# A change to a kernel

A Trainium2 kernel in raw Bass. Each change is traced through the code before it is run; then its result is given, and at the end why.

## The inputs

From the reference program:

~~~python
D_MODEL = 1024
BATCH = 1
SEQ = 256
DEPTH = 2
MEM_LEN = 256
EPS = 1e-6
CONV_A_WIDTH = D_MODEL // 2
CONV_A_KERNEL = 31
DIL_PATTERNS = ((128, 1), (512, 4), (2048, 16))
DIL_GROUPS = len(DIL_PATTERNS)
DIL_HEADS = 4
DIL_HEAD_DIM = 64
DIL_WIDTH = DIL_GROUPS * DIL_HEADS * DIL_HEAD_DIM
DIL_OUT = DIL_HEADS * DIL_HEAD_DIM
BLOCK = 128
SC_WIDTH = D_MODEL // 2
SC_KERNEL = 3
N_BRANCH = 3
OFF_A = 0
OFF_Q = OFF_A + 2 * CONV_A_WIDTH
OFF_K = OFF_Q + DIL_WIDTH
OFF_V = OFF_K + DIL_WIDTH
OFF_CB = OFF_V + DIL_WIDTH
OFF_CC = OFF_CB + SC_WIDTH
OFF_CH = OFF_CC + SC_WIDTH
OFF_G = OFF_CH + SC_WIDTH
N_IN = OFF_G + N_BRANCH * D_MODEL
XATTN_HEADS = 4
XATTN_HEAD_DIM = D_MODEL // XATTN_HEADS
D_FF = ((8 * D_MODEL // 3 + 255) // 256) * 256
N_EXPERTS = 8
TOP_K = 2
MOE_FF = 7 * D_MODEL // 2
N_DENSE = (DEPTH + 1) // 2
N_MOE = DEPTH // 2
kernel_name = "hybrid_conv_dilated_shortconv_moe_block"
_drawn_inputs = setup_inputs
def setup_inputs(seed: int = 0) -> dict:
    key = jax.random.key(seed)
    ks = iter(jax.random.split(key, 40))
    def nrm(shape, scale):
        return jax.random.normal(next(ks), shape, jnp.float32) * scale
    def gain(shape):
        return 1.0 + nrm(shape, 0.02)
    L = DEPTH
    return {
        "x": nrm((BATCH, SEQ, D_MODEL), 1.0),
        "mem": nrm((BATCH, MEM_LEN, D_MODEL), 1.0),
        "norm_mix_g": gain((L, D_MODEL)),
        "w_in": nrm((L, D_MODEL, N_IN), D_MODEL ** -0.5),
        "b_in": nrm((L, N_IN), 0.02),
        "a_conv_w": nrm((L, CONV_A_KERNEL, CONV_A_WIDTH), CONV_A_KERNEL ** -0.5),
        "a_conv_b": nrm((L, CONV_A_WIDTH), 0.02),
        "a_ln_g": gain((L, CONV_A_WIDTH)),
        "a_ln_b": nrm((L, CONV_A_WIDTH), 0.02),
        "a_w_out": nrm((L, CONV_A_WIDTH, D_MODEL), CONV_A_WIDTH ** -0.5),
        "b_w_out": nrm((L, DIL_OUT, D_MODEL), DIL_OUT ** -0.5),
        "c_conv_w": nrm((L, SC_KERNEL, SC_WIDTH), SC_KERNEL ** -0.5),
        "c_w_out": nrm((L, SC_WIDTH, D_MODEL), SC_WIDTH ** -0.5),
        "w_o": nrm((L, D_MODEL, D_MODEL), D_MODEL ** -0.5),
        "norm_x_g": gain((L, D_MODEL)),
        "norm_mem_g": gain((L, D_MODEL)),
        "xq_w": nrm((L, D_MODEL, D_MODEL), D_MODEL ** -0.5),
        "xk_w": nrm((L, D_MODEL, D_MODEL), D_MODEL ** -0.5),
        "xv_w": nrm((L, D_MODEL, D_MODEL), D_MODEL ** -0.5),
        "xo_w": nrm((L, D_MODEL, D_MODEL), D_MODEL ** -0.5),
        "norm_ffn_g": gain((L, D_MODEL)),
        "ffn_w1": nrm((N_DENSE, D_MODEL, D_FF), D_MODEL ** -0.5),
        "ffn_w3": nrm((N_DENSE, D_MODEL, D_FF), D_MODEL ** -0.5),
        "ffn_w2": nrm((N_DENSE, D_FF, D_MODEL), D_FF ** -0.5),
        "moe_router": nrm((N_MOE, D_MODEL, N_EXPERTS), D_MODEL ** -0.5),
        "moe_w1": nrm((N_MOE, N_EXPERTS, D_MODEL, MOE_FF), D_MODEL ** -0.5),
        "moe_w3": nrm((N_MOE, N_EXPERTS, D_MODEL, MOE_FF), D_MODEL ** -0.5),
        "moe_w2": nrm((N_MOE, N_EXPERTS, MOE_FF, D_MODEL), MOE_FF ** -0.5),
        "final_g": gain((D_MODEL,)),
    }
def setup_inputs(seed=0):
    import zlib
    import numpy as np
    out = dict(_drawn_inputs(seed))
    spreads = {}
    factors = {'a_ln_b': 2.807,
     'norm_x_g': 5.042,
     'norm_mem_g': 4.225,
     'final_g': 7.495,
     'norm_ffn_g': 3.41}
    for name, (base, spread) in spreads.items():
        noise = np.random.default_rng([zlib.crc32(name.encode()), seed]).standard_normal(out[name].shape)
        drawn = base * np.exp(spread * noise) if base else spread * noise
        out[name] = __import__('jax').numpy.asarray(drawn.astype(out[name].dtype))
    for name, factor in factors.items():
        out[name] = (out[name] * factor).astype(out[name].dtype)
    return out
~~~

## The kernel

This version passes the check below. Parts that the changes do not touch are left out, as marked.

~~~python
import concourse.bass as bass
from concourse import mybir
from contextlib import ExitStack
F32 = mybir.dt.float32
F32R = mybir.dt.float32r
BF16 = mybir.dt.bfloat16
U32 = mybir.dt.uint32
I32 = mybir.dt.int32
ALU = mybir.AluOpType
ACT = mybir.ActivationFunctionType
AX = mybir.AxisListType
P = 128
D = 1024
S = 256
DB = D // P
# ... lines 16 to 19 left out
AB = AW // P
KA, KC = 31, 3
GROUPS, HEADS, DH = 3, 4, 64
XH = 4
FF = 2816
FFB = FF // 256
NE, EFF = 8, 3584
FSTEPS = EFF // 512
SLOTS = 128
RAW, SPLIT = 6, 3
CW = 2048
NEG = -1e30
PLAN = [("agate", 0), ("aval", 0), ("agate", 1), ("aval", 1)]
# ... lines 33 to 38 left out
AT = {what: c for c, what in enumerate(PLAN)}
IN_BLOCK = {"aval": 0, "agate": 2, "q": 4, "k": 7, "v": 10, "cb": 13, "cc": 15, "ch": 17, "ga": 19, "gb": 23, "gc": 27}
C_FFN = len(PLAN)
# ... lines 42 to 48 left out
BASE = [0, 57 + 3 * FFB]
WT_BANK, XT_BANK, FINAL_BANK = (0, 1, 4, 5), (4, 5, 6, 1), (2, 3, 7, 0)
MOE = BASE[1] + 57
# ... lines 52 to 58 stand in the diff
    with ExitStack() as ctx:
        def sb(name, shape, dt=F32):
            return ctx.enter_context(nc.sbuf_tensor(name, shape, dt))
        def sem(name):
            return ctx.enter_context(nc.semaphore(name))
        raw = sb("raw", [P, RAW, CW])
        whi = sb("whi", [P, SPLIT, CW], F32R)
        wlo = sb("wlo", [P, SPLIT, CW], F32R)
        h_hl = sb("h_hl", [P, 2, DB, S], F32R)
        act_hl = sb("act_hl", [P, 4096], F32R)
        xT = sb("xT", [P, DB, S])
        memhat = sb("memhat", [P, DB, S])
        U = sb("U", [P, 14720])
        par = sb("par", [P, 4, P])
# ... lines 73 to 75 left out
        rstd = sb("rstd", [P, S])
        router = sb("router", [P, DB, NE])
        small = sb("small", [P, 36])
        bank = [ctx.enter_context(nc.psum_tensor(f"bank{i}", [P, 512], F32)) for i in range(8)]
# ... lines 80 to 89 left out
        def v(at, *shape):
            size = 1
            for s_ in shape:
                size *= s_
            ap = act_hl[:, at:at + size]
            return ap.rearrange("p (a b) -> p a b", a=shape[0]) if len(shape) == 2 else ap
        sq, hf = u(0, DB, S), u(2048, DB, S)
        qT, kT = u(0, 6, S), u(1536, 6, S)
        vtok = u(3072, TB, GROUPS * HEADS * DH)
        apad = u(4608, AB, KA - 1 + S)
        aacc, agate = u(5752, AB, S), u(5752, AB, S)
# ... lines 101 to 111 left out
        m_early = u(0, DB, S).bitcast(F32R)
        o_hi, o_lo = v(2048, 2, S), v(2560, 2, S)
        kx, qx = u(4096, DB, S), u(6144, DB, S)
        vx = u(8192, TB, D)
# ... lines 116 to 123 stand in the diff
        sel = u(6144, TB, NE, SLOTS)
        wsel = u(8448, TB, NE, SLOTS)
# ... lines 126 to 162 left out
        w_raw = [sem(f"w_raw{i}") for i in range(RAW)]
# ... lines 164 to 166 left out
        w_used = sem("w_used")
        in_par, in_x, in_mem, in_vb, in_rt = (sem(s_) for s_ in ("in_par", "in_x", "in_mem", "in_vb", "in_rt"))
# ... lines 169 to 172 left out
        x_ready = sem("x_ready")
# ... lines 174 to 177 left out
        ss_done = sem("ss_done")
        rt_ready = sem("rt_ready")
# ... lines 180 to 185 stand in the diff
        gated = sem("gated")
        pads = sem("pads")
# ... lines 188 to 190 left out
        ln_xc, ln_sq, ln_rt, ln_y = (sem(s_) for s_ in ("ln_xc", "ln_sq", "ln_rt", "ln_y"))
        a_f, a_hi_s, a_lo_s = sem("a_f"), sem("a_hi_s"), sem("a_lo_s")
        sc_done, mx_ready, pr_ready, pt_done, pT_ready, pv_done, o_ready = (
            sem(s_) for s_ in ("sc_done", "mx_ready", "pr_ready", "pt_done", "pT_ready", "pv_done", "o_ready"))
        oT_done, o_hi_s, o_lo_s = sem("oT_done"), sem("o_hi_s"), sem("o_lo_s")
        mg_hi_s, mg_lo_s = sem("mg_hi_s"), sem("mg_lo_s")
        xs_done, xm_ready, xp_ready, xn_ready, xpt_done, xpT_ready, xpv_done, xo_hi_s, xo_lo_s = (
            sem(s_) for s_ in ("xs_done", "xm_ready", "xp_ready", "xn_ready", "xpt_done", "xpT_ready",
                               "xpv_done", "xo_hi_s", "xo_lo_s"))
        z_ready = sem("z_ready")
        silu_s, g_s, g_hi_s, g_lo_s = sem("silu_s"), sem("g_s"), sem("g_hi_s"), sem("g_lo_s")
# ... lines 202 to 216 left out
        fo_done, fo_sq, fo_ms, fo_rt, fo_ready, out_sent = (
            sem(s_) for s_ in ("fo_done", "fo_sq", "fo_ms", "fo_rt", "fo_ready", "out_sent"))
# ... lines 219 to 221 left out
        def local(n):
            lay = int(n >= BASE[1])
            return lay, n - BASE[lay]
        def kind(n):
            return PLAN[local(n)[1]][0]
        def slot(n, r):
            return (n - EXTRAS * r) % RAW, (n - EXTRAS * r) // RAW + 1
        def landed(n):
            if EXTRA <= n < EXTRA + EXTRAS:
                return extra[n - EXTRA], w_extra[n - EXTRA], 16
            at, times = slot(n, int(n > EXTRA))
# ... lines 233 to 240 stand in the diff
                return x_ready, 12 * lay + (4 if kind(n) == "wo" else 8) + PLAN[c][1] + 1
            dense = [BASE[i] + k for i in range(LAYERS) for k in range(C_FFN) if PLAN[k][0] not in ("wo", "xo")]
            mine = by_vector(n)
            return (out_dve if mine else out_act), sum(1 for m in dense if m <= n and by_vector(m) == mine)
# ... lines 245 to 248 left out
        def _(sp):
            def load(at, src, wait=None, words=CW):
                if wait is not None:
                    sp.wait_ge(lo_ready, wait)
                sp.dma_start(raw[:, at, 0:words], src[:, 0:words]).then_inc(w_raw[at], 16)
# ... lines 254 to 333 left out
        def _(gp):
# ... lines 335 to 339 left out
            gp.affine_select(out=ident[:], in_=ident[:], compare_op=ALU.not_equal, fill=1.0, base=0,
                             pattern=[[-1, P]], channel_multiplier=1).then_inc(const, 1)
# ... lines 342 to 348 stand in the diff
                gp.memset(cpad[:, :, 0:KC - 1], 0.0).then_inc(pads, 1)
                if lay == 0:
# ... lines 351 to 357 stand in the diff
                        gp.tensor_tensor(sq[:, 2 * pair, :], sq[:, 2 * pair, :], sq[:, 2 * pair + 1, :], ALU.add)\
                          .then_inc(sq_sum, 1)
                        if pair:
                            gp.wait_ge(sq_sum, sums + 2 * pair)
                            gp.tensor_tensor(sq[:, 0, :], sq[:, 0, :], sq[:, 2 * pair, :], ALU.add).then_inc(sq_sum, 1)
# ... lines 363 to 402 left out
        def _(act):
            def split_at(src, arrived, value, n, used, words=CW):
                act.wait_ge(arrived, value)
                if used is not None:
                    act.wait_ge(w_used, used)
                act.activation(whi[:, n % SPLIT, 0:words], src[:, 0:words], ACT.Copy).then_inc(hi_ready, 1)
            def split(n):
                split_at(*landed(n), n, n - SPLIT + 1 if n >= SPLIT else None, used_words(n))
            def squares(q, pair):
                act.wait_ge(x_ready, 4 * q + pair + 1)
                if q and pair == 0:
                    act.wait_ge(ss_done, q)
                act.activation(sq[:, 2 * pair:2 * pair + 2, :], xT[:, 2 * pair:2 * pair + 2, :],
                               ACT.Square).then_inc(sq_ready, 1)
            def before_root():
                act.activation(small[:, 33:34], small[:, 32:33], ACT.Sqrt)
# ... lines 419 to 426 stand in the diff
            act.dma_start(prow[0:124, 0, :], b_in.rearrange("l (c p) -> (l c) p", p=P)).then_inc(in_par, 16)
# ... lines 428 to 430 left out
            for at, src in ((G_MIX, norm_mix_g), (G_X, norm_x_g), (G_MEM, norm_mem_g), (G_FFN, norm_ffn_g),
                            (A_CB, a_conv_b), (A_LG, a_ln_g), (A_LB, a_ln_b)):
                m = src.shape[0] * src.shape[1] // P
                act.dma_start(prow[at:at + m, 3, :], src.rearrange("l (c p) -> (l c) p", p=P)).then_inc(in_par, 16)
# ... lines 435 to 448 left out
            def bias(lay, cblock):
                return par[:, 0, 62 * lay + cblock:62 * lay + cblock + 1]
            def take(n, dst, func, lay, block_):
                src = bank[2 * (n % 2)]
                for i in range(2):
                    ins = act.activation(dst[i], src[:, 256 * i:256 * i + 256], func,
                                         bias=bias(lay, 2 * block_ + i))
# ... lines 456 to 464 left out
            def head_pT(lay, h):
# ... lines 466 to 468 left out
                act.activation(pT1[:, 2, :], bank[6][:, 0:256], ACT.Copy).then_inc(pT_ready, 1)
            def post(n):
                lay, c = local(n)
                b = BASE[lay]
                what, i = PLAN[c]
# ... lines 474 to 480 stand in the diff
                    take(n, [dst[:, 2 * i + k, :] for k in range(2)], ACT.Identity, lay, blk)
                elif what in ("q", "k"):
                    dst = qT if what == "q" else kT
                    take(n, [dst[:, 2 * i + k, :] for k in range(2)], ACT.Identity, lay, blk)
# ... lines 485 to 490 left out
                elif what in ("xk", "xq", "xv"):
                    src = bank[2 * (n % 2)][:].rearrange("p (a b) -> p a b", a=2)
                    dst = {"xk": kx[:, 2 * i:2 * i + 2, :], "xq": qx[:, 2 * i:2 * i + 2, :],
                           "xv": vx[:, :, 256 * i:256 * i + 256]}[what]
                    act.activation(dst, src, ACT.Copy).then_inc(out_act, 1)
# ... lines 496 to 501 stand in the diff
                    for k in range(4):
                        act.activation(memhat[:, 2 * k:2 * k + 2, :], bank[4 + k][:].rearrange("p (a b) -> p a b", a=2),
                                       ACT.Copy).then_inc(mT_ready, 1)
# ... lines 505 to 508 left out
                if n == 2:
                    act.wait_ge(mss_done, 1)
                    act.activation(rstd[:], bank[7][:, 0:256], ACT.Sqrt, bias=small[:, 32:33]).then_inc(mrt_ready, 1)
                if c == C_AT:
                    act.wait_ge(c_f, lay + 1)
                    act.activation(c_hi, cacc, ACT.Copy).then_inc(c_hi_s, 1)
# ... lines 515 to 540 left out
                if c == AT["xv", 2]:
                    for i in range(4):
                        act.wait_ge(xpt_done, 4 * lay + i + 1)
                        act.activation(pTx[:, 2 * i:2 * i + 2, :], bank[4 + i][:].rearrange("p (a b) -> p a b", a=2),
                                       ACT.Copy).then_inc(xpT_ready, 1)
                if c == AT["xv", 3]:
                    for i in range(4):
                        act.wait_ge(xpv_done, 4 * lay + i + 1)
                        act.activation(h_hl[:, 0, 2 * i:2 * i + 2, :], bank[4 + i][:].rearrange("p (a b) -> p a b", a=2),
# ... lines 550 to 560 stand in the diff
                if c == LN_AT[0]:
                    act.wait_ge(ln_xc, lay + 1)
                    act.activation(asq, aacc, ACT.Square).then_inc(ln_sq, 1)
                if c == LN_AT[1]:
                    act.wait_ge(ln_st, 2 * lay + 2)
                    act.activation(rstd[:], bank[LN_BANK[1]][:, 0:256], ACT.Sqrt, scale=float(D) / AW,
                                   bias=small[:, 32:33]).then_inc(ln_rt, 1)
                if c == LN_AT[1] + 1:
                    act.wait_ge(ln_y, lay + 1)
                    for k in range(AB):
                        ins = act.activation(asq[:, k, :], aacc[:, k, :], ACT.Silu,
                                             scale=par[:, 3, A_LG + 4 * lay + k:A_LG + 4 * lay + k + 1],
                                             bias=par[:, 3, A_LB + 4 * lay + k:A_LB + 4 * lay + k + 1])
                    ins.then_inc(a_f, 1)
                    act.wait_ge(a_f, lay + 1)
                    act.activation(a_hi, asq, ACT.Copy).then_inc(a_hi_s, 1)
                if c == MEM_AT[0]:
                    for half in range(2):
# ... lines 579 to 589 stand in the diff
                    post(n - SPLIT)
                    split(n)
                    after_split(n - SPLIT)
                if lay == 0:
                    f = b + C_FFN
                    for k in range(3):
# ... lines 596 to 620 stand in the diff
                        split(n + SPLIT)
# ... lines 622 to 634 left out
            def experts(r):
                first = MOE + NE * PER_E * r
# ... lines 637 to 709 left out
            for i in range(4):
# ... lines 711 to 713 left out
                if i % 2:
                    t = i // 2
                    act.wait_ge(fo_ms, t + 1)
                    act.activation(small[:, 6 + t:7 + t], small[:, 4 + t:5 + t], ACT.Sqrt, scale=1.0 / D,
                                   bias=small[:, 32:33]).then_inc(fo_rt, 1)
        @block.vector
        def _(dve):
            own = [0]
            def mine(ins):
                own[0] += 1
                ins.then_inc(dve_own, 1)
            def settled():
                dve.wait_ge(dve_own, own[0])
            def split_at(src, n, value, words=CW):
                dve.wait_ge(hi_ready, value)
                dve.tensor_tensor(wlo[:, n % SPLIT, 0:words], src[:, 0:words],
# ... lines 730 to 748 stand in the diff
                           .then_inc(h_lo_s, 1)
            dve.wait_ge(const, 5)
            mine(dve.tensor_scalar(ban[:, 0, :], dist, 0.0, NEG, ALU.is_lt, ALU.mult))
            mine(dve.tensor_scalar(ban[:, 1, :], dist, float(P), NEG, ALU.is_gt, ALU.mult))
            settled()
            mine(dve.tensor_tensor(mask[:, 0, :], ban[:, 0, :], ban[:, 1, :], ALU.add))
            for g, dilation in ((1, 4), (2, 16)):
# ... lines 756 to 760 left out
                settled()
            for i in range(4):
                dve.wait_ge(tr_done, 1 + i)
# ... lines 764 to 770 stand in the diff
                xb = xT[:, 2 * pair:2 * pair + 2, :]
                dve.tensor_tensor(xb, bank[2 * (n % 2)][:].rearrange("p (a b) -> p a b", a=2), xb, ALU.add)\
                   .then_inc(x_ready, 1)
            taps = [0, 0]
            def conv_a_ops(lay, count):
                for _ in range(count):
                    k, c = divmod(taps[0] - KA * AB * lay, AB)
                    w = par[:, 1 + lay, 4 * k + c:4 * k + c + 1]
                    src = apad[:, c, k:k + S]
# ... lines 780 to 822 left out
            def gate_out(n, k):
                what, i = PLAN[local(n)[1]]
                to = (merged if what == "cout" else gates)[:, 4 * i + 2 * k:4 * i + 2 * k + 2, :]
                return dve.tensor_tensor(to, bank[2 * (n % 2) + k][:].rearrange("p (a b) -> p a b", a=2), to, ALU.mult)
            def add_out(pair):
                to = merged[:, 2 * pair:2 * pair + 2, :]
                dve.tensor_tensor(to, gates[:, 2 * pair:2 * pair + 2, :], to, ALU.add).then_inc(gated, 1)
            def post(n):
                lay, c = local(n)
                b = BASE[lay]
# ... lines 833 to 849 stand in the diff
                    dve.tensor_tensor(vtok[:, :, 256 * i:256 * i + 256], src[:].rearrange("p (a b) -> p a b", a=2),
                                      vbias[:, 256 * i:256 * i + 256].unsqueeze(1).to_broadcast([P, TB, 256]), ALU.add)\
# ... lines 852 to 857 stand in the diff
                    s_, val = taken(b + AT[gate, 2 if alone else 2 * i + 1])
                    dve.wait_ge(s_, val)
                    if not alone:
                        mine(gate_out(n, 1))
                    gate_out(n, 0).then_inc(out_dve, 1)
                    if what != "cout":
                        s_, val = taken(n)
                        dve.wait_ge(s_, val)
# ... lines 866 to 869 left out
                elif (what, i) == ("ga", 3):
                    s_, val = taken(n)
# ... lines 872 to 918 left out
                if c == LN_AT[1] + 1:
# ... lines 920 to 922 left out
                    dve.tensor_tensor(aacc, aacc, rstd[:].unsqueeze(1).to_broadcast([P, AB, S]), ALU.mult).then_inc(ln_y, 1)
                if c == LN_AT[1] + 2:
                    dve.wait_ge(a_hi_s, lay + 1)
                    dve.tensor_tensor(a_lo, asq, a_hi.bitcast(F32), ALU.subtract).then_inc(a_lo_s, 1)
                if c in MEM_AT[1:]:
                    half = MEM_AT.index(c) - 1
                    dve.wait_ge(m_early_s, 2 * lay + half + 1)
                    dve.tensor_tensor(m_lo[:, 4 * half:4 * half + 4, :], hf[:, 4 * half:4 * half + 4, :],
                                      m_early[:, 4 * half:4 * half + 4, :].bitcast(F32), ALU.subtract).then_inc(m_lo_s, 1)
                if c == AT["ga", 3]:
                    for pair in range(4):
                        pr = slice(2 * pair, 2 * pair + 2)
                        dve.wait_ge(mg_hi_s, 4 * lay + pair + 1)
                        dve.tensor_tensor(h_hl[:, 1, pr, :], merged[:, pr, :], h_hl[:, 0, pr, :].bitcast(F32), ALU.subtract)\
# ... lines 937 to 943 stand in the diff
                        mine(dve.tensor_reduce(small[:, 24 + 2 * i:26 + 2 * i],
                                               bank[4 + i][:].rearrange("p (a b) -> p a b", a=2), AX.X, ALU.max))
                        settled()
                        dve.tensor_scalar(small[:, 8 + 2 * i:10 + 2 * i], small[:, 24 + 2 * i:26 + 2 * i], -1.0 / 16, None,
                                          ALU.mult).then_inc(xm_ready, 2)
# ... lines 949 to 956 left out
                if c == AT["xv", 3]:
                    for i in range(4):
                        dve.wait_ge(xo_hi_s, 4 * lay + i + 1)
                        dve.tensor_tensor(h_hl[:, 1, 2 * i:2 * i + 2, :], bank[4 + i][:].rearrange("p (a b) -> p a b", a=2),
# ... lines 961 to 1002 stand in the diff
                        post(n)
                        split(n + SPLIT)
# ... lines 1005 to 1143 left out
            for t in range(TB):
# ... lines 1145 to 1150 left out
                for i in range(2):
                    dve.scalar_tensor_tensor(yout[:, t, 512 * i:512 * i + 512], bank[FINAL_BANK[2 * t + i]][:],
                                             small[:, 6 + t:7 + t], gfin[:, 512 * i:512 * i + 512],
                                             op0=ALU.mult, op1=ALU.mult).then_inc(fo_ready, 1)
        @block.tensor
        def _(pe):
# ... lines 1157 to 1159 left out
                return pe.matmul(o, st[1], mv[0], start=False, stop=stop, **kw)
            def wt(n, k, cols, at, width):
# ... lines 1162 to 1174 stand in the diff
                    if o and midway:
                        midway()
                    for k in range(DB):
# ... lines 1178 to 1184 stand in the diff
                free(n)
                for t in range(TB):
                    for k in range(DB):
# ... lines 1188 to 1190 left out
                ins.then_inc(w_used, 1)
# ... lines 1192 to 1199 left out
            def chunk_out(n, hi, lo, kb, midway=None):
# ... lines 1201 to 1208 left out
                ins.then_inc(w_used, 1)
# ... lines 1210 to 1213 left out
            def norm_pair(q, pair):
                if q in SUMMED and pair < 3:
                    if pair == 2:
                        pe.wait_ge(sq_sum, 5 * SUMMED.index(q) + 5)
                        pe.matmul(norm_bank(q)[:, 0:256], ones[:], sq[:, 0, :], start=True, stop=False)
                    return
                pe.wait_ge(sq_ready, 4 * q + pair + 1)
                for k in (2 * pair, 2 * pair + 1):
# ... lines 1222 to 1227 stand in the diff
                        c, t = 2 * i + k // 2, k % 2
                        ins = pe.transpose(bank[banks[i]][:, P * k:P * k + P], src[:, t, P * c:P * c + P], ident[:])
# ... lines 1230 to 1233 left out
            pe.wait_ge(in_par, 11 * 16)
            for t in range(4):
# ... lines 1236 to 1243 stand in the diff
                    pe.wait_ge(s_, val)
                for g in range(GROUPS):
# ... lines 1246 to 1275 left out
            for lay in range(LAYERS):
                b = BASE[lay]
                for c, (what, i) in enumerate(PLAN):
# ... lines 1279 to 1298 left out
                                                   otok[:, t, P * i:P * i + P], ident[:])
                        ins.then_inc(oT_done, 1)
# ... lines 1301 to 1307 stand in the diff
                            s_, val = taken(b + cc)
                            pe.wait_ge(s_, val)
# ... lines 1310 to 1324 left out
                    if c == AT["xo", 0]:
                        s_, val = taken(b + AT["xv", 3])
# ... lines 1327 to 1353 left out
                    elif what == "aout":
                        pe.wait_ge(a_lo_s, lay + 1)
                        chunk_out(n, a_hi, a_lo, AB)
# ... lines 1357 to 1363 stand in the diff
                    elif (what, i) == ("wo", 0):
                        chunk_in(n, (mg_lo_s, 4 * lay))
                    elif (what, i) == ("xq", 0):
                        chunk_in(n, (h_lo_s, 12 * lay + 4))
                    elif (what, i) == ("xo", 0):
# ... lines 1369 to 1412 stand in the diff
                    ins = pe.transpose(bank[i][:, P * k:P * k + P], hf[:, c, P * (i // 2):P * (i // 2) + P], ident[:])
# ... lines 1414 to 1464 left out
                def up(c, e, o):
                    n0 = first + c
                    half = c % 2
                    pe.wait_ge(lo_ready, PER_E * e + n0 + 1)
                    for k in range(4):
                        tok = tuple(a[:, P * (4 * half + k):P * (4 * half + k) + P] for a in (he_hi, he_lo))
                        ins = three(o, tok, wt(n0, k, 512, 0, 512), half == 0 and k == 0, half == 1 and k == 3)
                    ins.then_inc(w_used, 1)
# ... lines 1473 to 1477 left out
                def down(c, e, f, half, k_e):
                    n0 = first + c
                    pe.wait_ge(lo_ready, PER_E * e + n0 + 1)
                    if half == 0:
                        pe.wait_ge(e_lo, k_e + f + 1)
                    for k in range(2):
                        at = P * (2 * half + k)
                        hid = (eT_hi[:, at:at + P], eT_lo[:, at:at + P])
                        for o in range(2):
                            ins = three(bank[4 + o][:], hid, wt(n0, k, D, 512 * o, 512), f == 0 and half == 0 and k == 0,
                                        f == FSTEPS - 1 and half == 1 and k == 1)
                    ins.then_inc(w_used, 1)
# ... lines 1490 to 1599 left out
    for lay in range(LAYERS):
# ... lines 1601 to 1603 left out
        for c, (what, i) in enumerate(PLAN):
# ... lines 1605 to 1654 left out
~~~

## The check

Each version is built for the chip and then run in the instruction-level simulator with its race detector on. The run must end, and the outputs must be finite and agree with the reference within bounds. A version can fail by a data race, a semaphore race, a deadlock, NaN or inf, wrong values, a read of memory that it has not written, or a refusal by the build. The simulator fills memory that was never written with NaN and refuses most reads of bytes that still belong to an earlier tile.

## Change 1, to the kernel above

~~~diff
--- before.py
+++ after.py
@@ -52,7 +52,8 @@
 PER_E = 6 * FSTEPS
 EXTRAS = 3
 EXTRA = MOE + NE * PER_E - EXTRAS
-SUMMED = (1, 2, 4, 5)
+SUMMED = (1, 2, 3, 4, 5)
+UNSCALED = (2, 3)
 G_MIX, G_X, G_MEM, G_FFN, A_CB, A_LG, A_LB, C_CW = 0, 16, 32, 48, 64, 72, 80, 88
 def trunk(nc, x, mem, norm_mix_g, b_in, a_conv_w, a_conv_b, a_ln_g, a_ln_b, c_conv_w, norm_x_g, norm_mem_g,
           norm_ffn_g, moe_router, final_g, stream, out):
@@ -116,8 +117,9 @@
         probx = u(10240, XH * TB, S)
         pTx = u(12288, XH * TB, S)
         m_hi, m_lo = v(0, DB, S), v(2048, DB, S)
+        xg_hi, xg_lo = v(0, DB, S), v(2048, DB, S)
         sil, gf = u(4096, 2, 512), u(5120, 2, 512)
-        g_hi, g_lo = v(0, 2, 512), v(1024, 2, 512)
+        g_hi, g_lo = (v(1536, 512), v(1024, 512)), (v(3584, 512), v(3072, 512))
         zerosf = u(6144, 256)
         zeros = zerosf.bitcast(BF16)
         htok = u(4096, TB, D)
@@ -180,6 +182,8 @@
         hf_ready = sem("hf_ready")
         h_hi_s = sem("h_hi_s")
         h_lo_s = sem("h_lo_s")
+        xg_hi_s, xg_lo_s, a_sig, gate_raw, ff_done = (
+            sem(s_) for s_ in ("xg_hi_s", "xg_lo_s", "a_sig", "gate_raw", "ff_done"))
         mf_ready, m_early_s, m_hi_s, m_lo_s = sem("mf_ready"), sem("m_early_s"), sem("m_hi_s"), sem("m_lo_s")
         out_act = sem("out_act")
         out_dve = sem("out_dve")
@@ -233,8 +237,13 @@
             return raw[:, at, :], w_raw[at], 16 * times
         def used_words(n):
             return 1024 if local(n)[1] < len(PLAN) and kind(n) == "bout" else CW
+        def unscaled(n):
+            lay, c = local(n)
+            return 3 * lay in UNSCALED and c < 4
+        def gain(q):
+            return (G_MIX, G_X, G_FFN)[q % 3] + 8 * (q // 3)
         def by_vector(n):
-            return kind(n) in ("aval", "ch", "v", "cout", "bout", "aout")
+            return kind(n) in ("aval", "ch", "v", "cout", "bout", "aout") or (unscaled(n) and kind(n) == "agate")
         def taken(n):
             lay, c = local(n)
             if kind(n) in ("wo", "xo"):
@@ -342,7 +351,7 @@
             for lay in range(LAYERS):
                 b = BASE[lay]
                 if lay:
-                    gp.wait_ge(h_lo_s, 16)
+                    gp.wait_ge(g_lo_s, FFB)
                 else:
                     gp.wait_ge(tr_done, 5)
                 gp.memset(apad[:, :, 0:KA - 1], 0.0).then_inc(pads, 1)
@@ -351,7 +360,7 @@
                     for k in range(4):
                         gp.wait_ge(msq_ready, k + 1)
                         gp.tensor_tensor(msq[:, 2 * k, :], msq[:, 2 * k, :], msq[:, 2 * k + 1, :], ALU.add).then_inc(msq_sum, 1)
-                for q in (3 * lay + 1, 3 * lay + 2):
+                for q in (1, 2, 3) if lay == 0 else (4, 5):
                     sums = 5 * SUMMED.index(q)
                     for pair in range(3):
                         gp.wait_ge(sq_ready, 4 * q + pair + 1)
@@ -419,8 +428,14 @@
             def root(q):
                 act.wait_ge(ss_done, q + 1)
                 act.activation(rstd[:], norm_bank(q)[:, 0:256], ACT.Sqrt, bias=small[:, 32:33]).then_inc(rt_ready, 1)
-            def norm_hi(q):
-                for pair in range(4):
+            def raw_hi(q, pair):
+                act.wait_ge(x_ready, 4 * q + pair + 1)
+                for c in (2 * pair, 2 * pair + 1):
+                    ins = act.activation(xg_hi[:, c, :], xT[:, c, :], ACT.Copy,
+                                         scale=par[:, 3, gain(q) + c:gain(q) + c + 1])
+                ins.then_inc(xg_hi_s, 1)
+            def norm_hi(q, pairs=range(4)):
+                for pair in pairs:
                     act.wait_ge(hf_ready, 4 * q + pair + 1)
                     act.activation(h_hl[:, 0, 2 * pair:2 * pair + 2, :], hf[:, 2 * pair:2 * pair + 2, :],
                                    ACT.Copy).then_inc(h_hi_s, 1)
@@ -474,7 +489,14 @@
                 act.wait_ge(w_used, n + 1)
                 if what in IN_BLOCK:
                     blk = IN_BLOCK[what] + i
-                if what == "agate":
+                if what == "agate" and unscaled(n):
+                    s_, val = taken(n)
+                    act.wait_ge(s_, val)
+                    for k in range(2):
+                        to = agate[:, 2 * i + k, :]
+                        ins = act.activation(to, to, ACT.Sigmoid, bias=bias(lay, 2 * blk + k))
+                    ins.then_inc(a_sig, 1)
+                elif what == "agate":
                     take(n, [agate[:, 2 * i + k, :] for k in range(2)], ACT.Sigmoid, lay, blk)
                 elif what in ("cb", "cc"):
                     dst = cb if what == "cb" else ccv
@@ -496,6 +518,8 @@
                 elif what == "wo":
                     squares(3 * lay + 1, i)
                 elif what == "xo":
+                    if lay == 0:
+                        raw_hi(2, i)
                     squares(3 * lay + 2, i)
                 if n == 0:
                     act.wait_ge(tr_done, 9)
@@ -550,11 +574,15 @@
                                        ACT.Copy).then_inc(xo_hi_s, 1)
                 if c == AT["xo", 3]:
                     before_root()
+                    if lay == 0:
+                        split(b + C_FFN + 2)
                     root(3 * lay + 2)
                     if lay == 0:
                         norm_hi(2)
             def after_split(n):
                 lay, c = local(n)
+                if unscaled(n) and c < 2:
+                    norm_hi(3 * lay, (2 * c, 2 * c + 1))
                 for h in range(HEADS):
                     if c == HEAD_AT[h]:
                         head_exp(lay, h)
@@ -579,11 +607,15 @@
                         act.wait_ge(mf_ready, 2 * lay + half + 1)
                         act.activation(m_early[:, 4 * half:4 * half + 4, :], hf[:, 4 * half:4 * half + 4, :],
                                        ACT.Copy).then_inc(m_early_s, 1)
-            def ffn_act(i, j, f0):
-                act.wait_ge(w_used, f0)
-                act.activation(sil[:, j, :], bank[2 * j][:], ACT.Silu).then_inc(silu_s, 1)
+            def ffn_act(i, j, f0, first=False):
+                if first:
+                    act.wait_ge(gate_raw, 1)
+                    act.activation(sil[:, j, :], sil[:, j, :], ACT.Silu).then_inc(silu_s, 1)
+                else:
+                    act.wait_ge(w_used, f0)
+                    act.activation(sil[:, j, :], bank[2 * j + 1][:], ACT.Silu).then_inc(silu_s, 1)
                 act.wait_ge(g_s, i + 1)
-                act.activation(g_hi[:, j, :], gf[:, j, :], ACT.Copy).then_inc(g_hi_s, 1)
+                act.activation(g_hi[j], gf[:, j, :], ACT.Copy).then_inc(g_hi_s, 1)
             for lay in range(LAYERS):
                 b = BASE[lay]
                 for n in range(b + SPLIT, b + C_FFN):
@@ -596,25 +628,29 @@
                         post(f - 3 + k)
                         if k < 2:
                             split(f + k)
-                    with act.Fori(0, (FFB - 1) // 2) as i:
+                    def steps(i, first):
                         for c in range(6):
                             n0 = f + 2 + c
                             if c == 2:
-                                ffn_act(2 * i, 0, 6 * i + f + 2)
+                                ffn_act(2 * i, 0, 6 * i + f + 2, first)
                             if c == 4:
                                 ffn_act(2 * i + 1, 1, 6 * i + n0 - 2)
-                            split_at(raw[:, n0 % RAW, :], w_raw[n0 % RAW], 16 * i + 16 * (n0 // RAW + 1), n0,
-                                     6 * i + n0 - SPLIT + 1)
+                            if c or not first:
+                                split_at(raw[:, n0 % RAW, :], w_raw[n0 % RAW], 16 * i + 16 * (n0 // RAW + 1), n0,
+                                         6 * i + n0 - SPLIT + 1)
+                    steps(0, True)
+                    with act.Fori(1, (FFB - 1) // 2) as i:
+                        steps(i, False)
                     split(f + 3 * FFB - 1)
                     ffn_act(FFB - 1, 0, f + 3 * FFB - 2)
                     split(BASE[1])
                     split(BASE[1] + 1)
                     for i in range(4):
+                        raw_hi(3, i)
                         squares(3, i)
                     before_root()
+                    split(BASE[1] + 2)
                     root(3)
-                    norm_hi(3)
-                    split(BASE[1] + 2)
                 else:
                     for n in range(MOE - SPLIT, MOE):
                         post(n)
@@ -730,19 +766,25 @@
                                   whi[:, n % SPLIT, 0:words].bitcast(F32), ALU.subtract).then_inc(lo_ready, 1)
             def split(n):
                 split_at(landed(n)[0], n, n + 1, used_words(n))
-            def normalise(q, gain, parts):
+            def raw_lo(q, pair):
+                dve.wait_ge(xg_hi_s, 4 * UNSCALED.index(q) + pair + 1)
+                for c in (2 * pair, 2 * pair + 1):
+                    ins = dve.scalar_tensor_tensor(xg_lo[:, c, :], xT[:, c, :], par[:, 3, gain(q) + c:gain(q) + c + 1],
+                                                   xg_hi[:, c, :].bitcast(F32), op0=ALU.mult, op1=ALU.subtract)
+                ins.then_inc(xg_lo_s, 1)
+            def reciprocal_root(q):
                 dve.wait_ge(rt_ready, q + 1)
                 mine(dve.reciprocal(rstd[:], rstd[:]))
-                if q == 0:
-                    split(0)
+            def normalise(q, parts, pairs=range(4)):
                 settled()
-                for pair in range(5):
-                    if pair < 4:
+                pairs = list(pairs)
+                for pair in pairs + [pairs[-1] + 1]:
+                    if pair in pairs:
                         for c in (2 * pair, 2 * pair + 1):
-                            ins = dve.scalar_tensor_tensor(hf[:, c, :], xT[:, c, :], par[:, 3, gain + c:gain + c + 1],
+                            ins = dve.scalar_tensor_tensor(hf[:, c, :], xT[:, c, :], par[:, 3, gain(q) + c:gain(q) + c + 1],
                                                            rstd[:], op0=ALU.mult, op1=ALU.mult)
                         ins.then_inc(hf_ready, 1)
-                    if pair and parts:
+                    if pair > pairs[0] and parts:
                         dve.wait_ge(h_hi_s, 4 * q + pair)
                         pr = slice(2 * pair - 2, 2 * pair)
                         dve.tensor_tensor(h_hl[:, 1, pr, :], hf[:, pr, :], h_hl[:, 0, pr, :].bitcast(F32), ALU.subtract)\
@@ -764,7 +806,9 @@
                 dve.tensor_copy(xT[:, 2 * i:2 * i + 2, :], bank[1 + i][:].rearrange("p (a b) -> p a b", a=2))\
                    .then_inc(x_ready, 1)
             dve.wait_ge(par_ready, 1)
-            normalise(0, G_MIX, True)
+            reciprocal_root(0)
+            split(0)
+            normalise(0, True)
             split(1)
             split(2)
             def residual(n, lay, pair):
@@ -833,17 +877,27 @@
                 what, i = PLAN[c]
                 src = bank[2 * (n % 2)]
                 dve.wait_ge(w_used, n + 1)
-                if what in ("aval", "ch"):
-                    s_, val = taken(n - 1)
-                    dve.wait_ge(s_, val)
+                if what == "agate" and unscaled(n):
+                    settled()
+                    dve.tensor_tensor(agate[:, 2 * i:2 * i + 2, :], src[:].rearrange("p (a b) -> p a b", a=2),
+                                      rstd[:].unsqueeze(1).to_broadcast([P, 2, S]), ALU.mult).then_inc(out_dve, 1)
+                elif what in ("aval", "ch"):
                     dve.wait_ge(pads, 2 * (lay + 1))
+                    if unscaled(n):
+                        mine(dve.tensor_tensor(apad[:, 2 * i:2 * i + 2, KA - 1:], src[:].rearrange("p (a b) -> p a b", a=2),
+                                               rstd[:].unsqueeze(1).to_broadcast([P, 2, S]), ALU.mult))
+                        settled()
+                        dve.wait_ge(a_sig, 2 * UNSCALED.index(3 * lay) - 2 + i + 1)
+                    else:
+                        s_, val = taken(n - 1)
+                        dve.wait_ge(s_, val)
                     for k in range(2):
                         at = 2 * i + k
                         dst = apad[:, at, KA - 1:] if what == "aval" else cpad[:, at, KC - 1:]
                         gate = (agate if what == "aval" else ccv)[:, at, :]
                         col = 62 * lay + 2 * (IN_BLOCK[what] + i) + k
-                        ins = dve.scalar_tensor_tensor(dst, src[:, 256 * k:256 * k + 256], par[:, 0, col:col + 1], gate,
-                                                       op0=ALU.add, op1=ALU.mult)
+                        ins = dve.scalar_tensor_tensor(dst, dst if unscaled(n) else src[:, 256 * k:256 * k + 256],
+                                                       par[:, 0, col:col + 1], gate, op0=ALU.add, op1=ALU.mult)
                     ins.then_inc(out_dve, 1)
                 elif what == "v":
                     dve.wait_ge(in_vb, 16 * (lay + 1))
@@ -852,6 +906,8 @@
                        .then_inc(out_dve, 1)
                 elif what in ("wo", "xo"):
                     residual(n, lay, i)
+                    if what == "xo" and lay == 0 and i:
+                        raw_lo(2, i - 1)
                 elif what in ("cout", "bout", "aout"):
                     gate = {"cout": "gc", "bout": "gb", "aout": "ga"}[what]
                     alone = (what, i) == ("aout", 1)
@@ -937,7 +993,8 @@
                            .then_inc(mg_lo_s, 1)
                 if c == AT["wo", 3] + 1:
                     dve.wait_ge(m_lo_s, 2 * lay + 2)
-                    normalise(3 * lay + 1, G_X + 8 * lay, True)
+                    reciprocal_root(3 * lay + 1)
+                    normalise(3 * lay + 1, True)
                 if c == AT["xv", 0]:
                     for i in range(4):
                         dve.wait_ge(xs_done, 4 * lay + i + 1)
@@ -961,42 +1018,72 @@
                                           h_hl[:, 0, 2 * i:2 * i + 2, :].bitcast(F32), ALU.subtract).then_inc(xo_lo_s, 1)
                 if c == AT["xo", 3]:
                     if lay == 0:
+                        raw_lo(2, 3)
+                        split(b + C_FFN + 2)
                         dve.memset(zerosf, 0.0).then_inc(z_ready, 1)
-                    normalise(3 * lay + 2, G_FFN + 8 * lay, lay == 0)
-            def ffn_dve(i, j):
-                dve.wait_ge(silu_s, i + 1)
-                dve.tensor_tensor(gf[:, j, :], bank[2 * j + 1][:], sil[:, j, :], ALU.mult).then_inc(g_s, 1)
+                    reciprocal_root(3 * lay + 2)
+                    normalise(3 * lay + 2, lay == 0)
+            def ffn_dve(i, j, first=False):
+                if first:
+                    scale = rstd[:].unsqueeze(1).to_broadcast([P, 2, S])
+                    pair = [t[:].rearrange("p (a b) -> p a b", a=2) for t in (bank[1], bank[0])]
+                    dve.wait_ge(w_used, BASE[0] + C_FFN + 1)
+                    dve.tensor_tensor(sil[:, j, :].rearrange("p (a b) -> p a b", a=2), pair[0], scale, ALU.mult)\
+                       .then_inc(gate_raw, 1)
+                    dve.wait_ge(w_used, BASE[0] + C_FFN + 2)
+                    mine(dve.tensor_tensor(gf[:, j, :].rearrange("p (a b) -> p a b", a=2), pair[1], scale, ALU.mult))
+                    settled()
+                    dve.wait_ge(silu_s, 1)
+                    dve.tensor_tensor(gf[:, j, :], gf[:, j, :], sil[:, j, :], ALU.mult).then_inc(g_s, 1)
+                else:
+                    dve.wait_ge(silu_s, i + 1)
+                    dve.tensor_tensor(gf[:, j, :], bank[2 * j][:], sil[:, j, :], ALU.mult).then_inc(g_s, 1)
                 dve.wait_ge(g_hi_s, i + 1)
-                dve.tensor_tensor(g_lo[:, j, :], gf[:, j, :], g_hi[:, j, :].bitcast(F32), ALU.subtract).then_inc(g_lo_s, 1)
+                dve.tensor_tensor(g_lo[j], gf[:, j, :], g_hi[j].bitcast(F32), ALU.subtract).then_inc(g_lo_s, 1)
+            def after_split(n):
+                lay, c = local(n)
+                if unscaled(n) and c < 2:
+                    normalise(3 * lay, True, (2 * c, 2 * c + 1))
             for lay in range(LAYERS):
                 b = BASE[lay]
                 for n in range(b + SPLIT, b + C_FFN):
                     post(n - SPLIT)
                     split(n)
+                    after_split(n - SPLIT)
                 if lay == 0:
                     f = b + C_FFN
                     for k in range(3):
                         post(f - 3 + k)
                         if k < 2:
                             split(f + k)
-                    with dve.Fori(0, (FFB - 1) // 2) as i:
+                    def steps(i, first):
                         for c in range(6):
                             n0 = f + 2 + c
                             if c == 2:
-                                ffn_dve(2 * i, 0)
+                                ffn_dve(2 * i, 0, first)
                             if c == 4:
                                 ffn_dve(2 * i + 1, 1)
-                            split_at(raw[:, n0 % RAW, :], n0, 6 * i + n0 + 1)
+                            if c or not first:
+                                split_at(raw[:, n0 % RAW, :], n0, 6 * i + n0 + 1)
+                    steps(0, True)
+                    with dve.Fori(1, (FFB - 1) // 2) as i:
+                        steps(i, False)
                     split(f + 3 * FFB - 1)
                     ffn_dve(FFB - 1, 0)
                     split(BASE[1])
-                    split(BASE[1] + 1)
                     for i in range(4):
-                        dve.wait_ge(w_used, BASE[1])
+                        if i < 3:
+                            dve.wait_ge(ff_done, i + 1)
+                        else:
+                            dve.wait_ge(w_used, BASE[1])
                         xb = xT[:, 2 * i:2 * i + 2, :]
                         dve.tensor_tensor(xb, bank[4 + i][:].rearrange("p (a b) -> p a b", a=2), xb, ALU.add)\
                            .then_inc(x_ready, 1)
-                    normalise(3, G_MIX + 8, True)
+                        if i:
+                            raw_lo(3, i - 1)
+                    raw_lo(3, 3)
+                    split(BASE[1] + 1)
+                    reciprocal_root(3)
                     split(BASE[1] + 2)
                 else:
                     for n in range(MOE - SPLIT, MOE):
@@ -1162,13 +1249,14 @@
                 return tuple(w[:, n % SPLIT, k * cols + at:k * cols + at + width] for w in (whi, wlo))
             def parts(hi, lo, k):
                 return hi[:, k, :], lo[:, k, :]
-            h_hi, h_lo = h_hl[:, 0, :, :], h_hl[:, 1, :, :]
+            h_parts, xg_parts = (h_hl[:, 0, :, :], h_hl[:, 1, :, :]), (xg_hi, xg_lo)
+            h_hi, h_lo = h_parts
             def free(n):
                 lay, c = local(n)
                 if c >= 2:
                     s_, val = taken(n - 2)
                     pe.wait_ge(s_, val)
-            def chunk_in(n, parts_ready=None, midway=None):
+            def chunk_in(n, parts_ready=None, midway=None, of=h_parts):
                 pe.wait_ge(lo_ready, n + 1)
                 free(n)
                 for o in range(2):
@@ -1178,7 +1266,7 @@
                         if parts_ready and o == 0 and k % 2 == 0:
                             pe.wait_ge(parts_ready[0], parts_ready[1] + k // 2 + 1)
                         ins = three(bank[2 * (n % 2)][:, 256 * o:256 * o + 256], wt(n, k, 256, 128 * o, 128),
-                                    parts(h_hi, h_lo, k), k == 0, k == DB - 1)
+                                    parts(*of, k), k == 0, k == DB - 1)
                 ins.then_inc(w_used, 1)
             def chunk_tok(n, hi, lo):
                 pe.wait_ge(lo_ready, n + 1)
@@ -1222,6 +1310,9 @@
                     ins = pe.matmul(norm_bank(q)[:, 0:256], ones[:], sq[:, k, :], start=k == 0, stop=k == DB - 1)
                 if pair == 3:
                     ins.then_inc(ss_done, 1)
+            def norm(q):
+                for pair in range(4):
+                    norm_pair(q, pair)
             def turn_in(src, banks):
                 for i in range(4):
                     for k in range(4):
@@ -1236,8 +1327,7 @@
                 rows = 112 if t == 3 else 124
                 ins = pe.transpose(bank[0][:, P * t:P * t + rows], prow[0:rows, t, :], ident[0:rows, 0:rows])
             ins.then_inc(tr_done, 1)
-            for pair in range(4):
-                norm_pair(0, pair)
+            norm(0)
             def scores(lay, h):
                 if h == 0:
                     s_, val = taken(BASE[lay] + AT["k", 2])
@@ -1301,7 +1391,7 @@
                     for pair in range(4):
                         if c == AT["wo", pair] + 2:
                             norm_pair(3 * lay + 1, pair)
-                        if c == AT["xo", pair] + 2:
+                        if lay and c == AT["xo", pair] + 2:
                             norm_pair(3 * lay + 2, pair)
                     if c == AT["xv", 1]:
                         for cc in (AT["xk", 3], AT["xq", 3]):
@@ -1357,7 +1447,10 @@
                     elif what == "bout":
                         pe.wait_ge(o_lo_s, lay + 1)
                         chunk_out(n, o_hi, o_lo, 2, mean_sum if c == LN_AT[0] + 1 else None)
-                    elif c == 0:
+                    elif unscaled(n):
+                        chunk_in(n, (xg_lo_s, 4 * UNSCALED.index(3 * lay)) if c == 0 else None,
+                                 (lambda: norm(3 * lay)) if c == 0 else None, xg_parts)
+                    elif c == (4 if 3 * lay in UNSCALED else 0):
                         chunk_in(n, (h_lo_s, 12 * lay))
                     elif c == LN_AT[1] + 1:
                         chunk_in(n, midway=square_sum)
@@ -1369,44 +1462,51 @@
                         chunk_in(n, (xo_lo_s, 4 * lay))
                     else:
                         chunk_in(n)
-                for pair in (2, 3):
-                    norm_pair(3 * lay + 2, pair)
+                if lay:
+                    for pair in (2, 3):
+                        norm_pair(3 * lay + 2, pair)
                 if lay == 0:
                     f = b + C_FFN
-                    def up(n0, value, bk, new=False):
+                    def up(n0, value, bk, of=h_parts, parts_ready=None, midway=None):
                         pe.wait_ge(lo_ready, value)
                         for o in range(2):
+                            if o and midway:
+                                midway()
                             for k in range(DB):
-                                if new and o == 0 and k % 2 == 0:
-                                    pe.wait_ge(h_lo_s, 8 + k // 2 + 1)
+                                if parts_ready and o == 0 and k % 2 == 0:
+                                    pe.wait_ge(parts_ready[0], parts_ready[1] + k // 2 + 1)
                                 ins = three(bank[bk][:, 256 * o:256 * o + 256], wt(n0, k, 256, 128 * o, 128),
-                                            parts(h_hi, h_lo, k), k == 0, k == DB - 1)
+                                            parts(*of, k), k == 0, k == DB - 1)
                         ins.then_inc(w_used, 1)
-                    def down(n0, value, steps, j):
+                    def down(n0, value, steps, j, last=False):
                         pe.wait_ge(lo_ready, value)
                         pe.wait_ge(g_lo_s, steps)
                         for o in range(DB):
                             for k in range(2):
-                                hid = tuple(a[:, j, 256 * k:256 * k + 256] for a in (g_hi, g_lo))
+                                hid = tuple(a[j][:, 256 * k:256 * k + 256] for a in (g_hi, g_lo))
                                 ins = three(bank[4 + o // 2][:, 256 * (o % 2):256 * (o % 2) + 256],
                                             wt(n0, k, D, P * o, P), hid, False, False,
                                             skip_group_check=True)
+                            if last and o % 2 and o < DB - 1:
+                                ins.then_inc(ff_done, 1)
                         ins.then_inc(w_used, 1)
-                    up(f, f + 1, 0, True)
-                    up(f + 1, f + 2, 1)
+                    up(f, f + 1, 1, xg_parts, (xg_lo_s, 0), lambda: norm(2))
+                    up(f + 1, f + 2, 0, xg_parts)
                     pe.wait_ge(z_ready, 1)
+                    pe.wait_ge(rt_ready, 3)
                     for o in range(4):
                         pe.matmul(bank[4 + o][:], zeros[:, 0:P], zeros, start=True, stop=False, skip_group_check=True)
-                    with pe.Fori(0, (FFB - 1) // 2) as i:
+                    def steps(i, first):
                         for j in (1, 2):
                             c = 3 * (j - 1)
                             bk = 2 * (j % 2)
-                            up(f + 2 + c, 6 * i + f + 3 + c, bk)
-                            up(f + 3 + c, 6 * i + f + 4 + c, bk + 1)
+                            up(f + 2 + c, 6 * i + f + 3 + c, bk + 1, parts_ready=(h_lo_s, 8) if first and j == 1 else None)
+                            up(f + 3 + c, 6 * i + f + 4 + c, bk)
                             down(f + 4 + c, 6 * i + f + 5 + c, 2 * i + j, (j - 1) % 2)
-                    down(f + 3 * FFB - 1, f + 3 * FFB, FFB, (FFB - 1) % 2)
-                    for pair in range(4):
-                        norm_pair(3, pair)
+                    steps(0, True)
+                    with pe.Fori(1, (FFB - 1) // 2) as i:
+                        steps(i, False)
+                    down(f + 3 * FFB - 1, f + 3 * FFB, FFB, (FFB - 1) % 2, True)
             def rows(i):
                 for k in range(4):
                     c = 4 * (i % 2) + k
~~~

### Trace

1. Hunks in order.
 - SUMMED gains 3; UNSCALED = (2, 3).
 - `xg_hi/xg_lo` alias `m_hi/m_lo`; `g_hi/g_lo` become two 512-word pieces each (hi at 1536, 1024; lo at 3584, 3072).
 - Five semaphores are added, with `unscaled` and `gain`; layer 1 `agate` moves to the vector engine.
 - GpSimd waits `g_lo_s` 11 instead of `h_lo_s` 16, and q=3 joins its layer 0 sums.
 - ACT: `raw_hi`, paired `norm_hi`, in-place sigmoid, the first FFN step peeled, split moves.
 - DVE: `raw_lo`, `reciprocal_root`, paired `normalise`, rescaled `agate`/`aval`, first `ffn_dve`, residual by `ff_done`.
 - PE: `xg_parts`, `norm(2)` and `norm(3)` as midways, bank swap 1/0 and 3/2, `ff_done`, peeled step.

2. Sums. Do the SUMMED indices agree? For q=3 the index is 2, so `sums`=10. GpSimd pairs 0, 1, 2 give five increments, passing waits 12 and 14. PE waits `sq_sum` 5*2+5=15. q=4 now starts at 15 on both sides. `squares(3,0)` waits `ss_done` 3, raised by the last q=2 matmul, so `sq` is free. Both sides agree.

3. Early `xg` for q=2. `raw_hi(2, i)` overwrites `m_hi`, which PE reads in the memory projections. ACT's `post` begins with `act.wait_ge(w_used, n + 1)` for an xo chunk, and then x_ready 8+i+1; PE matmuls finish in program order, so projections issued before xo are done. The PLAN tail is not printed, but xo consumes their attention result. `raw_lo(2, pair)` waits `xg_hi_s` pair+1; the call in `post(xo,i)` handles i-1 and xo 3 handles 2 and 3. Four increments result, the number `up(f)` waits for with base 0.

4. Could the root deadlock? Take f=57. ACT, after xo 3, runs `split(59)`, which waits w_used 57 (chunk 56 done), then `root(2)` waiting ss_done 3. PE's `up(57)` needs lo_ready 58 (split earlier) and xg_lo_s 4, then `norm(2)` needs sq_sum 10 and sq_ready 12. DVE's `raw_lo(2,3)` precedes its `split(59)` and `reciprocal_root(2)`. No wait points backward. `up(58)` needs lo_ready 59, from split(58) before `post(56)`. Then PE waits z_ready and rt_ready 3, both reached.

5. Bank reuse at that point. Bank 0 still holds xo 3 (n=56, even). `up(57)` writes bank 1, and only `up(58)` writes bank 0. By then PE has waited xg_lo_s 4, which follows xg_hi_s 4, which follows x_ready 12, the increment of the residual that reads bank 0. `norm_bank` is not printed; the new `pe.wait_ge(rt_ready, 3)` before the bank 4 to 7 clear covers a norm bank among those. Which bank it is stays unread.

6. First FFN step. DVE waits w_used 58, writes `sil` half 0 from bank 1 times rstd and raises gate_raw. The reciprocal was settled inside `normalise`. It waits w_used 59, scales bank 0 into `gf`, settles, waits silu_s 1, and multiplies in place. ACT waits gate_raw 1, runs Silu in place, then waits g_s 1. One PSUM input per DVE instruction: legal. `g_hi[0]` lies on `xg_hi` chunks 6 and 7; its write follows g_s 1, hence w_used 59, when both xg readers are complete.

7. Skipped split. With `first`, c=0 is omitted because `split(59)` already ran on both engines. c=1 does 60: ACT waits w_used 58. PE's `up(59)` waits lo_ready 60 and h_lo_s 9 to 12; q=0, 1, 2 produce 4 each, so 12 is reached. `Fori(1, 5)` covers trips 1 to 4, which with the peeled one makes the old five.

8. Bank swap in the loop. PE puts gate in `bk + 1` and up in `bk`; j=1 gives banks 3, 2 and ACT reads `bank[2 * j + 1]`=3, DVE 2. j=2 gives 1, 0, matched by slot 0. At trip 1, `up(65)` rewrites bank 3 after the previous `down` waited g_lo_s 2, after its readers. The last step is index 10, slot 0, banks 1 and 0: matched.

9. FFN residual. The last `down` raises ff_done after o=1, 3, 5 and w_used 90 after o=7. DVE reads bank 4+i only after that bank's last matmul; PE is then in a later bank. `raw_hi(3,2)` writes 1024..1535, the hi piece of slot 1, whose last reader was the preceding `down`, complete before ff_done 3. Is slot 0 at 1536 still read while pair 3 writes it? Pair 3 waits x_ready 16, hence w_used 90, so the last `down` is done. The lo pieces at 3072 and 3584 follow through xg_hi_s.

10. Layer 1 start, BASE[1]=90. `chunk_in(90)` waits lo_ready 91 and xg_lo_s 5 to 8, then runs `norm(3)` midway. ACT's `split(92)` waits w_used 90, already reached, then root(3). DVE's `split(91)` and `reciprocal_root(3)` follow `raw_lo`; `split(90)` precedes. PE has all it needs before rt_ready 4, so no cycle forms.

11. `agate` 90: DVE waits w_used 91, settles rstd, writes `agate`, raises out_dve. `by_vector` counts it there, and ACT's `taken(n)` matches; ACT raises a_sig. `aval` 91 waits pads 4, writes `apad`, settles, waits a_sig 2*1-2+0+1=1; `aval` 93 waits 2. rstd stays the q=3 value through chunk 93.

12. Does the pads memset strike live FFN data? `apad` (4608 on) overlaps `sil` and `gf`. GpSimd waits g_lo_s 11, one per FFN step, after ACT's last `sil` and `gf` reads. It also comes after the q=3 sums, which do not depend on pads.

13. Paired normalise: pairs (0,1) raise hf_ready 13, 14 and h_lo_s 13, 14; (2,3) raise 15, 16, waiting h_hi_s 15 and 16. h_hl was last read by FFN ups, done by w_used 91. Chunk c=4 waits (h_lo_s, 12), giving 13 to 16. Should c=4 take a branch in the missing lines, its wait is not visible; nothing printed shows that.

14. Operand legality: Copy into F32R with a [P,1] scale is an ACTIVATE with a per-partition pointer scale, which the Trainium skill allows. `raw_lo` subtracts that rounded part from the same product, so hi+lo equals x times gain. Deferring rstd is exact algebra, since it varies only by token.

15. Weighing. No printed line fails. The riskiest access is the reuse of `xg` words by `g_hi`/`g_lo` and back, closed by `dve.wait_ge(w_used, BASE[0] + C_FFN + 2)` and by the x_ready chain behind ff_done. Residual doubt sits in the unprinted `norm_bank` and PLAN. The forecast is a pass.

Verdict before the run: it passes the check (chance of passing: 79 in 100).

### Result

The version passed the check. It also gave the right result on a Trainium2 chip.

## Why change 1 passed

A near version failed with a data race:

~~~text
PsumBankConflict: PSUM bank conflict (core 0): DVE READ(bank0) and the earlier PE WRITE(bank0) both use PSUM bank 0, partitions 0-31, and nothing orders them: the earlier instruction is PE instruction #2907 and engine DVE is only synchronized with PE instructions through #2895.
Prior Instruction I-8968 :  PE Matmult out=[dt.float32@bank0_set:[[512, 128], [1, 256]]] in=[dt.float32r@act_hl_set+768:[[4096, 128], [1, 256]], dt.float32r@wlo_set+768:[[6144, 128], [1, 128]]] start_tensor_calc=False stop_tensor_calc=False tile_size=(128, 128) tile_position=(0, 0) 
[cut]
~~~

From that version to this one (the hunks that bear on the fault; 4 others are left out):

~~~diff
--- before.py
+++ after.py
@@ -1026,5 +1027,5 @@
                 if first:
                     scale = rstd[:].unsqueeze(1).to_broadcast([P, 2, S])
-                    pair = [t[:].rearrange("p (a b) -> p a b", a=2) for t in (bank[0], bank[1])]
+                    pair = [t[:].rearrange("p (a b) -> p a b", a=2) for t in (bank[1], bank[0])]
                     dve.wait_ge(w_used, BASE[0] + C_FFN + 1)
                     dve.tensor_tensor(sil[:, j, :].rearrange("p (a b) -> p a b", a=2), pair[0], scale, ALU.mult)\
@@ -1490,6 +1491,6 @@
                                 ins.then_inc(ff_done, 1)
                         ins.then_inc(w_used, 1)
-                    up(f, f + 1, 0, xg_parts, (xg_lo_s, 0), lambda: norm(2))
-                    up(f + 1, f + 2, 1, xg_parts)
+                    up(f, f + 1, 1, xg_parts, (xg_lo_s, 0), lambda: norm(2))
+                    up(f + 1, f + 2, 0, xg_parts)
                     pe.wait_ge(z_ready, 1)
                     pe.wait_ge(rt_ready, 3)
~~~

The easiest break is the start of the FFN. Chunk 56 (xo 3) sits in bank 0 until DVE's `residual` reads it, and `up(f)` does not call `free`. In the near version `up(f, f + 1, 0, xg_parts, ...)` wrote bank 0. It waits xg_lo_s 1 before k=0 and 2 before k=2, and `raw_lo(2, 1)`, which supplies the second, is issued in xo 2's post, before xo 3's `residual`.

The message fits. Input act_hl+768 is `xg_hi` chunk 3, and wlo+768 is slot 0 (57 % 3), k=3, o=0. PE #2907 is twelve PE instructions past #2895, which fits four k of three matmuls after the end of chunk 56. The message does not name the DVE read, but it must be xo 3's `residual`: the next DVE read of bank 0, in `ffn_dve`, waits w_used 58, which is past #2907.

Here `up(f, f + 1, 1, ...)` fills bank 1. Bank 0 waits for `up(f + 1, f + 2, 0, xg_parts)`, issued after xg_lo_s 4. That increment follows xg_hi_s 4, whose `raw_hi(2, 3)` waits x_ready 12, raised by that residual. `(bank[1], bank[0])` makes DVE take gate and up from the swapped banks.

The deciding rule is the message's: two engines may not use one bank and the same partitions with nothing to order them. The Trainium skill's PSUM page says the hardware does not arbitrate such accesses and raises an error.

The trace in hindsight. Step 5 decided it: it noted that bank 0 still holds xo 3 and followed xg_lo_s 4 back to x_ready 12, exactly the pair behind the near version's conflict. Step 6 checked that the first gate and up reads use banks 1 and 0. Recounted: sq_sum 15 for q=3, h_lo_s 13 to 16, g_lo_s 11, a_sig 1 and 2, and w_used 90 all hold.

Steps 3, 5 and 13 leaned on the unprinted PLAN, `norm_bank` and missing branches. The simulator pass shows no conflict from them in this build, and the chip run gave the right result.

To carry over. When a matmul is moved ahead of the normalisation that used to hold it back, check which bank still holds an unread result, and whether the first partial wait the matmul now takes, not the last, comes after that bank's reader.
